# A change to a kernel

A Trainium2 kernel in raw Bass. Each change is traced through the code before it is run; then its result is given, and at the end why.

## The inputs

From the reference program:

~~~python
D_MODEL = 1024
BATCH = 1
SEQ = 256
DEPTH = 2
N_MIXERS = 2
N_A_LAYERS = (DEPTH + 1) // 2
N_B_LAYERS = DEPTH // 2
ATT_HEADS = 16
ATT_KV_HEADS = 4
HEAD_DIM = D_MODEL // ATT_HEADS
GROUP = ATT_HEADS // ATT_KV_HEADS
IDX_HEADS = 8
IDX_DIM = 64
TOPK_MAX = 256
Q_BLOCK = 128
ROPE_THETA = 10000.0
Q_COLS = ATT_HEADS * HEAD_DIM
KV_COLS = ATT_KV_HEADS * HEAD_DIM
IQ_COLS = IDX_HEADS * IDX_DIM
IK_COLS = IDX_DIM
IW_COLS = IDX_HEADS
IN_COLS = Q_COLS + 2 * KV_COLS + IQ_COLS + IK_COLS + IW_COLS
RWKV_HEAD = 64
RWKV_HEADS = D_MODEL // RWKV_HEAD
DECAY_LORA = 64
ICL_LORA = 64
GATE_LORA = 160
LNX_EPS = 64e-5
D_FF = 4 * D_MODEL
NORM_EPS = 1e-6
N_MIXERS_2 = 4
CONV_WIDTH = 3
CONV_DIM = D_MODEL
DIL_WINDOWS = (128, 512, 2048)
DIL_RATES = (1, 4, 16)
DIL_HEADS = 8
DIL_HEAD_DIM = D_MODEL // DIL_HEADS
DIL_DIM = DIL_HEADS * DIL_HEAD_DIM
SWA_HALF = 128
SWA_Q_HEADS = 16
SWA_KV_HEADS = 4
SWA_HEAD_DIM = 64
SWA_DIM = SWA_Q_HEADS * SWA_HEAD_DIM
DIFF_HEADS = 8
def setup_inputs(seed=0):
    out = dict(first_inputs(seed))
    for name, value in second_inputs(seed + 1).items():
        if name != "x":
            out[name + "_2"] = value
    return out
def setup_inputs(seed=0):
    import zlib
    import numpy as np
    out = dict(_drawn_inputs(seed))
    spreads = {}
    factors = {'rwkv_w1': 8.0,
     'rwkv_w2': 8.0,
     'rwkv_a0': 3.184,
     'rwkv_a1': 3.501,
     'rwkv_a2': 3.645,
     'rwkv_k_k': 4.519,
     'rwkv_k_a': 4.311,
     'rwkv_r_k': 3.441,
     'rwkv_lnx_w': 7.426,
     'rwkv_lnx_b': 7.47,
     'norm_g_2': 5.55,
     'final_g_2': 2.829}
    for name, (base, spread) in spreads.items():
        noise = np.random.default_rng([zlib.crc32(name.encode()), seed]).standard_normal(out[name].shape)
        drawn = base * np.exp(spread * noise) if base else spread * noise
        out[name] = __import__('jax').numpy.asarray(drawn.astype(out[name].dtype))
    for name, factor in factors.items():
        out[name] = (out[name] * factor).astype(out[name].dtype)
    return out
~~~

## The kernel

This version passes the check below. Parts that the changes do not touch are left out, as marked.

~~~python
from contextlib import ExitStack
import numpy as np
import concourse.bass as bass
from concourse import mybir
F32 = mybir.dt.float32
F32R = mybir.dt.float32r
BF16 = mybir.dt.bfloat16
ACT = mybir.ActivationFunctionType
ALU = mybir.AluOpType
AX = mybir.AxisListType
P = 128
SEQ = 256
TILES = SEQ // P
D = 1024
# ... lines 15 to 20 left out
BLOCK = 512
PER_BLOCK = 4
RING = 4
# ... lines 24 to 40 left out
FF_STEPS = FF // BLOCK
RN = 64
PAIRS = D // P
CHUNK = 64
CHUNKS = SEQ // CHUNK
DECAY_SCALE = -float(np.exp(-0.5))
LNX_EPS = 64e-5
# ... lines 48 to 51 left out
STREAM = {}
# ... lines 53 to 55 left out
    STREAM[_name] = _at
# ... lines 57 to 69 left out
def shape_constants():
    p = np.arange(P)
    t = np.arange(SEQ)
    ident = np.eye(P, dtype=np.float32)
    row = p[:, None] % CHUNK
    col = np.arange(CHUNK)[None, :]
    strict, incl = row < col, row <= col
# ... lines 77 to 89 stand in the diff
        "rope128": rope_rows(DIL_HD, P)[:, :, dil_order()],
        "unit": (row == col).astype(np.float32),
        "minus_unit": -(row == col).astype(np.float32),
        "own_mask": -(strict & block16).astype(np.float32),
        "cross_mask": -cross_mask.astype(np.float32),
        "key_mask": -strict.astype(np.float32),
# ... lines 96 to 103 left out
    at = dil_order()
    dil = np.zeros((P, TILES, BLOCK))
    for i in range(TILES):
        for g, keys, first in dil_keys(i):
# ... lines 108 to 112 left out
def program(nc, A, out):
    parts, parts_bf = shape_constants()
    with ExitStack() as keep:
# ... lines 116 to 120 left out
        bank = [keep.enter_context(nc.psum_tensor(f"bank{b}", [P, BLOCK], F32)) for b in range(8)]
        raw = sb("raw", [P, RING, GRAN])
        def scope(plan):
            with ExitStack() as s:
                return plan(room(s))
        def scan_temps(t, u):
            return dict(tok=t(f"tok{u}", [P, 8, P]), aw=t(f"aw{u}", [P, 8, 2, CHUNK]), reads=t(f"reads{u}", [P, 8, 2, CHUNK]),
# ... lines 128 to 136 stand in the diff
        n_const = sum(int(np.prod(v.shape[1:])) for v in parts.values())
        n_const_bf = sum(int(np.prod(v.shape[1:])) for v in parts_bf.values())
        const = sb("const", [P, n_const])
        const_bf = sb("const_bf", [P, n_const_bf], BF16)
# ... lines 141 to 149 left out
        per_head = sb("per_head", [P, SEQ])
        view, at = {}, 0
# ... lines 152 to 155 left out
        at = 0
# ... lines 157 to 162 left out
        diag = per_head[:, :].rearrange("p (i t) -> p i t", i=TILES)
        ident, ident_bf, ones, unit = view["ident"], view["ident_bf"], view["ones"], view["unit"]
        rope64 = view["rope64"].rearrange("p (a t) -> p a t", a=2)
        rope128 = view["rope128"].rearrange("p (a t) -> p a t", a=2)
        causal = view["causal"].rearrange("p (i s) -> p i s", i=TILES)
        dil_mask = view["dil_mask"].rearrange("p (i s) -> p i s", i=TILES)
# ... lines 169 to 175 stand in the diff
        xn = scope(xn_plan)
        def mixer_plan(t):
            g2 = t("g2", [GHALF, 2, D])
# ... lines 179 to 185 stand in the diff
            act_hi.append(sb(f"act_hi{u}", [P, KT, SEQ], F32R))
            act_lo.append(sb(f"act_lo{u}", [P, KT, SEQ], F32R))
        def dsa_plan(t):
            return dict(
# ... lines 190 to 242 left out
        R = scope(rwkv_plan)
# ... lines 244 to 248 left out
        def column(first, n=KT):
# ... lines 250 to 258 left out
        loaded = [sem(f"granule_loaded{s}") for s in range(RING)]
        hi_ready, lo_ready, granule_used = sem("hi_ready"), sem("lo_ready"), sem("granule_used")
# ... lines 261 to 282 left out
        hT_edge, shifted, mixed, mix_hi, mix_lo = (sem(n) for n in ("hT_edge", "shifted", "mixed", "mix_hi", "mix_lo"))
        hT_ready, rkv_copied, lora_full, mid_ready = (sem(n) for n in ("hT_ready", "rkv_copied", "lora_full", "mid_ready"))
        kk_made, kk_squared, kk_sums, kk_spread, kk_ready = (sem(n) for n in ("kk_made", "kk_squared", "kk_sums", "kk_spread", "kk_ready"))
        sums_ready, rw_root, rw_inverse = sem("head_sums_ready"), sem("head_roots"), sem("head_inverses")
# ... lines 287 to 291 left out
        glora_full, glora_ready, gain_ready = sem("glora_full"), sem("glora_ready"), sem("gain_ready")
        less_ready = sem("less_k_a_ready")
        b_ready, b_late, operands, operands_late = sem("b_ready"), sem("b_late"), sem("scan_operands"), sem("scan_operands_late")
        bonus_step, late_step, bonus_made, bonus_full, bonus_taken, offset_ready = (sem(n) for n in ("bonus_step", "late_step", "bonus_made", "bonus_full", "bonus_taken", "offset_ready"))
        sc_pe, sc_act, sc_dve = ([sem(f"scan_{w}{u}") for u in range(2)] for w in ("products", "scalar", "vector"))
        chain_full, chain_scaled, chain_ready, y_full, y_ready = (sem(n) for n in ("chain_full", "chain_scaled", "chain_ready", "y_full", "y_ready"))
        y_sq, var_full, spread_full, y_gained, out_step = (sem(n) for n in ("y_sq", "var_full", "spread_full", "y_gained", "out_step"))
# ... lines 299 to 302 left out
        SCAN_TURNS = PAIRS // 4
# ... lines 304 to 314 left out
        MLP_TURN = (4, 5, 0, 1)
        LATE_TURN = (6, 7, 4, 2)
        RKV_TURN = (6, 7, 2, 3)
        KINDS = (1, 0, 2)
# ... lines 319 to 324 stand in the diff
        def turned_units(u):
            return u + max(0, u - KV_HEADS)
        turned_before = turned_units(TILES * KV_HEADS)
        def number(base, k, it, turn=8):
            return base + k if it is None else it * turn + (base + k)
        @block.sync
        def _(sp):
            def load(base, k, src, it=None, turn=8):
                g, slot = number(base, k, it, turn), (base + k) % RING
                if it is not None or g >= RING:
                    sp.wait_ge(lo_ready, g - RING + 1)
# ... lines 336 to 404 left out
        def _(pool):
            def root(n, i):
                pool.wait_ge(sums_full, TILES * n + i + 1)
                pool.tensor_tensor(rstd[:, i:i + 1], total[:, i:i + 1], half_neg[:, i:i + 1], ALU.pow).then_inc(rstd_ready, 1)
# ... lines 409 to 510 left out
                        moved = pool.tensor_scalar(mixer["vT"][:, pair, :], mixer["vT"][:, pair, :], LNX_B[:, pair:pair + 1], None, ALU.add)
                    moved.then_inc(late_step, 1)
                    pool.wait_ge(late_step, 2 + 2 * u + b // 2)
                    pool.tensor_tensor(mixer["vT"][:, at, :], mixer["vT"][:, at, :], glora[:, at, :], ALU.mult).then_inc(offset_ready, 1)
# ... lines 515 to 521 left out
                    pool.tensor_tensor(R["pinv"][:, :, c * CHUNK:(c + 1) * CHUNK], R["y"][:, :, c, :],
                                       mixer["a"][:, :, c * CHUNK:(c + 1) * CHUNK], ALU.mult).then_inc(y_gained, 1)
# ... lines 524 to 542 left out
        def _(act):
            def split_hi(base, k, it=None, turn=8):
                g, slot = number(base, k, it, turn), (base + k) % RING
                lap = (base + k) // RING + 1
                act.wait_ge(loaded[slot], 16 * lap if it is None else it * (16 * turn // RING) + 16 * lap)
                if it is not None or g >= RING:
                    act.wait_ge(granule_used, g - RING + 1)
                act.activation(w_hi[:, slot, :], raw[:, slot, :], ACT.Copy).then_inc(hi_ready, 1)
            def split_block(base, k0, it=None, turn=8):
                for q in range(PER_BLOCK):
                    split_hi(base, k0 + q, it, turn)
# ... lines 554 to 675 left out
            def mlp(l):
# ... lines 677 to 722 left out
                last = FF_STEPS - 1
# ... lines 724 to 730 left out
            def rwkv_in():
                base = STREAM["rkv"]
                def round_mix(j, parts=range(4)):
                    for b in parts:
                        act.wait_ge(mixed, 4 * TO_SPLIT[j] + b + 1)
                        act.activation(act_hi[j % 2][:, 2 * b:2 * b + 2, :], MIXED[TO_SPLIT[j]][:, 2 * b:2 * b + 2, :], ACT.Copy).then_inc(mix_hi, 1)
                def leave(n):
                    act.wait_ge(granule_used, base + PER_BLOCK * (n + 1))
                    c, half = n // 2, n % 2
                    for j in range(2):
                        src = bank[2 * half + j][:, :]
                        if c < 2:
                            at = 4 * half + 2 * j
                            dst, src = R["k" if c == 0 else "rr"][:, at:at + 2, :], src.rearrange("p (k t) -> p k t", k=2)
                            act.activation(dst, src, ACT.Copy).then_inc(rkv_copied, 1)
# ... lines 746 to 777 left out
                def open_gates(half):
                    for pair in range(4 * half, 4 * half + 4):
                        act.wait_ge(lora2_full, 2 * (pair // 2) + 2)
                        src = slice(pair % 2 * SEQ, (pair % 2 + 1) * SEQ)
                        for j, (bias, dst) in enumerate(((W0, less), (A0, mixer["a"]))):
                            sg = act.activation(dst[:, pair, :], bank[4 + 2 * (pair % 4 // 2) + j][:, src], ACT.Sigmoid, bias=bias[:, pair:pair + 1])
                        sg.then_inc(lora2_ready, 1)
# ... lines 785 to 793 left out
                act.activation(R["mid"][LORA:P, :], bank[4][LORA:P, 0:SEQ], ACT.Copy).then_inc(mid_ready, 1)
# ... lines 795 to 817 left out
                for b in range(4):
                    act.wait_ge(glora_full, b + 1)
                    act.activation(glora[:, 2 * b:2 * b + 2, :], bank[b][:, :].rearrange("p (k t) -> p k t", k=2), ACT.Copy).then_inc(glora_ready, 1)
                decays(1)
            def decays(half):
                at = slice(4 * half, 4 * half + 4)
                act.wait_ge(cum_less, half + 1)
                act.activation(R["sg"][:, at, :], less[:, at, :], ACT.Exp, scale=DECAY_SCALE)
                act.activation(R["pinv"][:, at, :], R["cum"][:, at, :], ACT.Exp, scale=-DECAY_SCALE).then_inc(exp_step, 1)
                act.wait_ge(exp_step, 2 * half + 1)
# ... lines 828 to 836 stand in the diff
                    act.activation(mixer["vT"][:, 2 * b:2 * b + 2, :], bank[4 + b][:, :].rearrange("p (k t) -> p k t", k=2), ACT.Copy).then_inc(vT_ready, 1)
            def scan_loop():
                def tiles(b, n=8):
                    return bank[b][:, 0:n * CHUNK].rearrange("p (j t) -> p j t", t=CHUNK)
                def pairs_of(b):
                    return bank[b][:, :].rearrange("p (c s t) -> p c s t", c=CHUNKS, s=2)
                def product(u, it, name):
                    act.wait_ge(sc_pe[u], at_pe(it, name))
                for it in range(SCAN_TURNS):
# ... lines 846 to 850 left out
                    for u in range(2):
                        product(u, it, "square")
                        act.wait_ge(sc_dve[u], at_dve(it, "square_t"))
                        act.activation(scan[u]["n"][:, :, :], tiles(4 * u + 1), ACT.Copy).then_inc(sc_act[u], 1)
                    for u in range(2):
                        product(u, it, "fourth")
                        act.wait_ge(sc_dve[u], at_dve(it, "fourth_t"))
                        act.activation(scan[u]["n"][:, :, :], tiles(4 * u), ACT.Copy).then_inc(sc_act[u], 1)
                    for u in range(2):
                        product(u, it, "eighth")
                        act.activation(scan[u]["m"][:, :, :], tiles(4 * u), ACT.Copy).then_inc(sc_act[u], 1)
                    for u in range(2):
                        product(u, it, "kept")
                        act.activation(scan[u]["aw"][:, :, 0, :], tiles(4 * u + 2), ACT.Copy).then_inc(sc_act[u], 1)
                    for u in range(2):
                        product(u, it, "half")
                        act.activation(scan[u]["n"][:, :, :], tiles(4 * u), ACT.Copy).then_inc(sc_act[u], 1)
                    for u in range(2):
                        product(u, it, "taken")
                        act.activation(scan[u]["aw"][:, :, 1, :], tiles(4 * u + 3), ACT.Copy).then_inc(sc_act[u], 1)
# ... lines 871 to 876 stand in the diff
                        for h, rows in enumerate((slice(0, RN), slice(RN, P))):
                            mv = act.activation(R["uv"][rows, pair, :, h, :], pairs_of(4 * u + 2)[rows, :, 1, :], ACT.Copy)
# ... lines 879 to 884 stand in the diff
                        act.activation(R["y"][:, pair:pair + 2, :, :].rearrange("p a c t -> p (a c) t"), tiles(4 * u), ACT.Copy).then_inc(sc_act[u], 1)
            def rwkv_out():
                SQ = R["sg"]
                def square_y(c):
                    if c:
                        act.wait_ge(y_ready, c)
                    else:
# ... lines 892 to 913 stand in the diff
                    square(xn[:, i, HALVES[n]], spare[i][:, n * BLOCK:(n + 1) * BLOCK], (gained0, gained1)[n][:, i:i + 1], gained, count)
                junk = [act_f[:, 4 * i:4 * i + 4, :].rearrange("p k t -> p (k t)") for i in range(TILES)]
                spare = [act_lo[1][:, 4 * i:4 * i + 4, :].rearrange("p k t -> p (k t)") for i in range(TILES)]
                for i in range(TILES):
# ... lines 918 to 935 left out
                for half in range(2):
                    at = 16 * half
                    split_block(base, at + 4)
                    act.wait_ge(granule_used, base + at + 4)
# ... lines 940 to 950 left out
                    act.wait_ge(granule_used, base + at + 16)
# ... lines 952 to 955 left out
                    for j in range(2):
                        act.wait_ge(conv_y, 2 * half + j + 1)
                        dst = slice(4 * half + 2 * j, 4 * half + 2 * j + 2)
                        act.activation(act_hi[1][:, dst, :], two(C["y"], j), ACT.Copy).then_inc(act_hi_ready, 1)
                split_block(STREAM["conv_out"], 4)
            def dilated():
# ... lines 962 to 973 left out
                with act.Fori(0, 6) as it:
                    for n in range(2):
                        split_block(base, 4 * n + 4, it)
                        act.wait_ge(granule_used, it * 8 + (base + 4 * (n + 1)))
                        for j in range(2):
                            rope_move(it * 4 + (8 + 2 * n + j), 2 * n + j, bank[2 * n + j][:, :], L["xs"], L["rot"], BLOCK, DIL_HD // 2)
                for n in range(4):
# ... lines 981 to 984 left out
                    act.wait_ge(granule_used, base + PER_BLOCK * (13 + n))
                    for i in range(TILES):
                        dst = L["z" if n < 2 else "v"][:, i, n % 2 * BLOCK:(n % 2 + 1) * BLOCK]
                        act.activation(dst, bank[2 * (n % 2) + i][:, :], ACT.Silu if n < 2 else ACT.Copy).then_inc(vz_copied, 1)
# ... lines 989 to 998 left out
                def copy_pT(u):
# ... lines 1000 to 1002 left out
                    act.activation(LA["pT"][:, u % 2, :, :], bank[4 + u % 2][:, 0:SEQ].rearrange("p (s t) -> p s t", s=TILES), ACT.Copy).then_inc(pT_ready_act, 1)
# ... lines 1004 to 1029 left out
        def _(dve):
            def split_lo(base, k, it=None, turn=8):
                g, slot = number(base, k, it, turn), (base + k) % RING
                dve.wait_ge(hi_ready, g + 1)
                dve.tensor_tensor(w_lo[:, slot, :], raw[:, slot, :], w_hi[:, slot, :].bitcast(F32), ALU.subtract).then_inc(lo_ready, 1)
            def split_block(base, k0, it=None, turn=8):
                for q in range(PER_BLOCK):
                    split_lo(base, k0 + q, it, turn)
# ... lines 1038 to 1221 left out
            def mlp(l, following):
# ... lines 1223 to 1241 left out
                last = FF_STEPS - 1
# ... lines 1243 to 1294 left out
            def rwkv_in():
# ... lines 1296 to 1298 left out
                def mix_part(pos, *parts):
                    for b in parts:
# ... lines 1301 to 1304 left out
                        mm.then_inc(mixed, 1)
                def rest_part(j, *parts):
                    for b in parts:
                        dve.wait_ge(mix_hi, 4 * j + b + 1)
                        at = (slice(None), slice(2 * b, 2 * b + 2), slice(None))
                        dve.tensor_tensor(act_lo[j % 2][at], MIXED[TO_SPLIT[j]][at], act_hi[j % 2][at].bitcast(F32), ALU.subtract).then_inc(mix_lo, 1)
# ... lines 1311 to 1313 left out
                def sum_decays(half):
# ... lines 1315 to 1320 left out
                    dve.tensor_tensor(less[:, at, :], R["cum"][:, at, :], less[:, at, :], ALU.subtract).then_inc(cum_less, 1)
                for b in range(4):
                    dve.wait_ge(hT_ready, b + 1)
                    at = slice(2 * b, 2 * b + 2)
                    dve.tensor_tensor(xx[:, at, :], hT[:, at, 0:SEQ], hT[:, at, 1:SEQ + 1], ALU.subtract).then_inc(shifted, 1)
# ... lines 1326 to 1348 left out
                dve.wait_ge(mix_lo, 4)
# ... lines 1350 to 1356 left out
                dve.tensor_tensor(R["raw_kk"], R["k"][:, :, :], K_K.unsqueeze(2).broadcast_to([P, PAIRS, SEQ]), ALU.mult).then_inc(kk_made, 1)
                splits(14, 15)
                dve.wait_ge(mix_lo, 12)
# ... lines 1360 to 1364 left out
                dve.tensor_scalar(per_head[:, :], bank[1][:, 0:SEQ], 1e-24, None, ALU.max).then_inc(sums_ready, 1)
# ... lines 1366 to 1372 left out
                dve.tensor_tensor(mixer["a"][:, at, :], mixer["a"][:, at, :], R["kk"][:, at, :], ALU.mult).then_inc(b_ready, 1)
# ... lines 1374 to 1386 left out
            def means(half):
                dve.wait_ge(rkv_copied, 10 + 2 * half)
                at = slice(4 * half, 4 * half + 4)
                for h, rows in enumerate((slice(RN, P), slice(0, RN))):
                    dve.tensor_reduce(R["v_mean"][rows, at, :].rearrange("p a c -> p (a c)"),
# ... lines 1392 to 1400 stand in the diff
                    for slot, src in ((h, mixer["a"]), (1 - h, R["k"])):
                        dve.tensor_tensor(R["bk"][rows, at, :, slot, :].rearrange("p a c t -> p (a c) t"),
                                          src[rows, at, :].rearrange("p a (c t) -> p (a c) t", t=CHUNK),
                                          R["pinv"][rows, at, :].rearrange("p a (c t) -> p (a c) t", t=CHUNK), ALU.mult)
                dve.tensor_tensor(R["kk"][:, at, :], R["kk"][:, at, :], R["sg"][:, at, :], ALU.mult)
# ... lines 1406 to 1410 left out
            def scan_loop():
# ... lines 1412 to 1417 left out
                for it in range(SCAN_TURNS):
                    def product(u, name):
                        dve.wait_ge(sc_pe[u], at_pe(it, name))
                    def done(u, name):
                        dve.wait_ge(sc_dve[u], at_dve(it, name))
                    def grow(u, name):
                        product(u, name)
                        q = scan[u]["q"][:, :, :]
                        dve.tensor_tensor(q, q, tiles(4 * u + 1), ALU.add).then_inc(sc_dve[u], 1)
                    for u in range(2):
# ... lines 1428 to 1433 left out
                            cut = dve.tensor_tensor(scan[u]["cross"][:, w, :, :], tiles(4 * u), all_tiles(cross_mask[:, w, :]), ALU.mult)
                        cut.then_inc(sc_dve[u], 1)
                        dve.tensor_tensor(q, n, all_tiles(unit), ALU.add).then_inc(sc_dve[u], 1)
                    if it == 0:
                        means(1)
                    for u in range(2):
                        product(u, "square")
                        dve.transpose(scan[u]["m"][:, :, :].rearrange("p j t -> p (j t)"), bank[4 * u + 1][:, :]).then_inc(sc_dve[u], 1)
                        product(u, "keys")
                        dve.tensor_tensor(scan[u]["keys"][:, :, :], tiles(4 * u), all_tiles(key_mask), ALU.mult).then_inc(sc_dve[u], 1)
                        product(u, "reads")
                        for h in range(2):
                            cut = dve.tensor_tensor(scan[u]["reads"][:, :, h, :], tiles(4 * u + 2 + h), all_tiles(read_mask), ALU.mult)
                        cut.then_inc(sc_dve[u], 1)
                    for u in range(2):
# ... lines 1449 to 1451 left out
                        dve.transpose(scan[u]["m"][:, :, :].rearrange("p j t -> p (j t)"), bank[4 * u][:, :]).then_inc(sc_dve[u], 1)
                    for u in range(2):
                        grow(u, "grow2")
                    if it == SCAN_TURNS - 1:
                        for u in range(2):
                            for half in range(2):
# ... lines 1458 to 1460 left out
                                dve.tensor_tensor(mixer["vT"][:, at, :], mixer["vT"][:, at, :], bank[4 * u + 2 + half][:, :].rearrange("p (k t) -> p k t", k=2), ALU.mult).then_inc(bonus_taken, 1)
                    for u in range(2):
                        grow(u, "grow3")
                        done(u, "grow3")
                        dve.transpose(scan[u]["m"][:, :, :].rearrange("p j t -> p (j t)"), scan[u]["q"][:, :, :].rearrange("p j t -> p (j t)")).then_inc(sc_dve[u], 1)
                    for u in range(2):
                        grow(u, "grow4")
                        done(u, "grow4")
                        dve.transpose(scan[u]["m"][:, :, :].rearrange("p j t -> p (j t)"), scan[u]["q"][:, :, :].rearrange("p j t -> p (j t)")).then_inc(sc_dve[u], 1)
# ... lines 1470 to 1475 stand in the diff
                        for h, rows in enumerate(halves):
# ... lines 1477 to 1484 stand in the diff
                        dve.tensor_tensor(r, r, bank[4 * u + 1][:, 0:6 * CHUNK].rearrange("p (a t) -> p a t", a=2), ALU.add).then_inc(sc_dve[u], 1)
                        product(u, "flow")
                        dve.tensor_tensor(R["kk"][:, at, CHUNK:3 * CHUNK].rearrange("p a (c t) -> p a c t", c=2),
                                          bank[4 * u + 2][:, 0:4 * CHUNK].rearrange("p (a c t) -> p a c t", a=2, c=2),
                                          unit.unsqueeze(1).unsqueeze(1).broadcast_to([P, 2, 2, RN]), ALU.add).then_inc(sc_dve[u], 1)
                        dve.tensor_tensor(R["g"][:, at, 0:3, :], bank[4 * u + 3][:, 0:6 * CHUNK].rearrange("p (a c t) -> p a c t", a=2, c=3),
                                          R["pc"][:, at, 0:3].unsqueeze(3).broadcast_to([P, 2, 3, RN]), ALU.mult).then_inc(sc_dve[u], 1)
            def rwkv_out():
                state, G, Y = R["state"], R["g"], R["y"]
                def rows(b):
                    return bank[b][:, :].rearrange("p (a n) -> p a n", a=PAIRS)
                def add_y(c):
                    dve.wait_ge(y_full, c)
                    dve.tensor_tensor(Y[:, :, c, :], Y[:, :, c, :], rows(2 + c % 2), ALU.add).then_inc(y_ready, 1)
                for u in range(2):
# ... lines 1500 to 1505 stand in the diff
                    dve.tensor_tensor(st, rows(c - 1), R["pc"][:, :, c:c + 1].broadcast_to([P, PAIRS, RN]), ALU.mult).then_inc(chain_scaled, 1)
# ... lines 1507 to 1535 stand in the diff
            def conv():
                base = STREAM["conv"]
                dve.wait_ge(mod_ready, 4)
                scale_turned(5, 0, act_f, gain[:, 0, :], f_ready, mod_col[:, 0, 0:KT], LATE_TURN)
                scale_turned(5, 1, act_f, gain[:, 0, :], f_ready, mod_col[:, 0, 0:KT], LATE_TURN)
# ... lines 1541 to 1557 left out
                for half in range(2):
# ... lines 1559 to 1561 left out
                    dve.wait_ge(granule_used, base + at + 8)
# ... lines 1563 to 1578 left out
                    dve.wait_ge(granule_used, base + at + 12)
# ... lines 1580 to 1590 left out
                    for j in range(2):
                        dve.wait_ge(act_hi_ready, 4 * 5 + 2 * half + j + 1)
                        dst = slice(4 * half + 2 * j, 4 * half + 2 * j + 2)
                        dve.tensor_tensor(act_lo[1][:, dst, :], two(C["y"], j), act_hi[1][:, dst, :].bitcast(F32), ALU.subtract).then_inc(act_lo_ready, 1)
# ... lines 1595 to 1673 left out
        def _(pe):
            def token_tile(i, slot, hi, lo, kts, n, dst, first, last):
                for kk, kt in enumerate(kts):
                    at = slice(kk * n, (kk + 1) * n)
                    x_hi, x_lo = hi[:, kt, i * P:(i + 1) * P], lo[:, kt, i * P:(i + 1) * P]
                    begin, end = first and kk == 0, last and kk == len(kts) - 1
                    pe.matmul(dst, x_hi, w_hi[:, slot, at], start=begin, stop=False, skip_group_check=True)
                    pe.matmul(dst, x_hi, w_lo[:, slot, at], start=False, stop=False, skip_group_check=True)
                    mm = pe.matmul(dst, x_lo, w_hi[:, slot, at], start=False, stop=end, skip_group_check=True)
                return mm
            def token_granule(g, slot, hi, lo, kts, n, banks, first, last):
                pe.wait_ge(lo_ready, g + 1)
                for i in range(TILES):
                    mm = token_tile(i, slot, hi, lo, kts, n, banks[i], first, last)
                mm.then_inc(granule_used, 1)
# ... lines 1689 to 1736 left out
            def mlp_turn(l, half):
                for i in range(TILES):
                    pe.wait_ge(x_updated, 8 * l + 2 * half + i + 1)
                    for b in (2 * half, 2 * half + 1):
                        for kk in range(2):
                            kt = 2 * b + kk
                            mm = pe.transpose(bank[MLP_TURN[b]][:, (kk * TILES + i) * P:(kk * TILES + i + 1) * P],
                                              X[:, i, kt * P:(kt + 1) * P], ident)
                        if i == TILES - 1:
                            mm.then_inc(turned, 1)
            def wait_act(s, q):
                pe.wait_ge(act_lo_ready, 4 * s + q + 1)
            def out_linear(name, s, u=0, following=None, by_tile=False):
                for b in range(2):
                    banks = (bank[2 * b][:, :], bank[2 * b + 1][:, :])
                    first = STREAM[name] + PER_BLOCK * b
# ... lines 1753 to 1879 left out
            def mlp(l):
# ... lines 1881 to 1907 left out
                def last_down(it, k0, slot):
# ... lines 1909 to 1913 left out
                    for i in range(TILES):
                        for q in range(PER_BLOCK):
                            mm = down_tile(i, 1, q, (base + k0 + q) % RING, slot, False, True)
                            if i == TILES - 1:
                                mm.then_inc(granule_used, 1)
# ... lines 1919 to 1937 left out
            def mod_gate(n, banks=(5, 3)):
                at = 2 * D + n * BLOCK
                pe.matmul(bank[banks[n]][:, :], ones, M["mod_all"][:, at:at + BLOCK], start=True, stop=True).then_inc(mod_full, 1)
            def rwkv_in():
# ... lines 1942 to 1946 left out
                def lora_decay_and_rate():
                    pe.wait_ge(mod_ready, 4)
                    pe.wait_ge(mixed, 12)
# ... lines 1950 to 1954 left out
                def lora_gate():
                    pe.wait_ge(mixed, 24)
# ... lines 1957 to 1973 left out
                for n in range(6):
# ... lines 1975 to 1980 left out
                    if n == 4:
                        pe.wait_ge(mid_ready, 3)
                        pe.wait_ge(sums_ready, 1)
                    for q in range(PER_BLOCK):
                        if n % 2 == 0:
                            pe.wait_ge(mix_lo, 4 * c + q + 1)
# ... lines 1987 to 1992 left out
                        if n == 4 and q == 1:
                            pe.wait_ge(rw_inverse, 1)
                            pe.wait_ge(lora2_ready, 4)
                            spread(4).then_inc(kk_spread, 1)
                    if n == 1:
                        lora_decay_and_rate()
                    if n == 3:
                        lora_gate()
                        pe.wait_ge(kk_squared, 1)
                        head_sums(1, R["kk_square"]).then_inc(kk_sums, 1)
# ... lines 2003 to 2006 left out
            halves = (slice(0, RN), slice(RN, P))
            def head_sums(b, values, at=slice(0, SEQ)):
                for par in range(2):
# ... lines 2010 to 2020 stand in the diff
                for b in range(4):
                    pe.wait_ge(rkv_copied, 10 + 2 * (b // 2))
                    for j in range(2):
                        at, dst = slice((2 * b + j) * P, (2 * b + j + 1) * P), bank[b][:, j * SEQ:(j + 1) * SEQ]
                        for m in range(2):
                            mm = pe.matmul(dst, mixer["g2"][:, m, at], R["gmid"][:, m, :], start=m == 0, stop=m == 1)
# ... lines 2027 to 2036 left out
            def scan_loop():
                tiles = [(p, c, h) for p in range(2) for c in range(CHUNKS) for h in range(2)]
                for it in range(SCAN_TURNS):
# ... lines 2040 to 2148 left out
                    for u in range(2):
                        def both(p, c, h):
                            return R["uv"][:, 4 * it + 2 * u + p, c, h, :]
                        def keys(p, c, h):
# ... lines 2153 to 2176 left out
            def rwkv_out():
# ... lines 2178 to 2186 left out
                for u in range(2):
                    pe.wait_ge(sc_dve[u], at_dve(SCAN_TURNS - 1, "gain"))
                    pe.wait_ge(sc_act[u], at_act(SCAN_TURNS - 1, "y"))
                for c in range(1, CHUNKS):
                    if c > 1:
                        pe.wait_ge(chain_ready, c - 1)
                    if c < CHUNKS - 1:
                        chunk_products(c - 1, chunk(R["kk"], c), states(c)).then_inc(chain_full, 1)
# ... lines 2195 to 2215 stand in the diff
                turn_scaled(2, xn, LATE_TURN, lambda: mod_columns(1, 0))
                mod_columns(1, 1)
                for half in range(2):
                    for n, (left, count) in enumerate(((conv_x, 1), (conv_t, 1), (conv_b, 1), (conv_z, 2))):
                        if half:
                            pe.wait_ge(left, count)
# ... lines 2222 to 2325 left out
~~~

## The check

Each version is built for the chip and then run in the instruction-level simulator with its race detector on. The run must end, and the outputs must be finite and agree with the reference within bounds. A version can fail by a data race, a semaphore race, a deadlock, NaN or inf, wrong values, a read of memory that it has not written, or a refusal by the build. The simulator fills memory that was never written with NaN and refuses most reads of bytes that still belong to an earlier tile. The race detector takes semaphore waits and drains, with what follows from them, as order. Queue order serves between TensorE's matmuls and transposes, except in the row-tile case below; on another engine it does not order a compute instruction's write after an earlier compute instruction's read, whatever the distance. It also counts as data races, when nothing orders them, two engines on one PSUM bank and 32-partition quadrant, reads included; two matmuls from different row tiles of one tiling mode into one bank and quadrant; and two Pool instructions in which different Q7 cores both read or both write the same 16 partitions, the cores being counted from each operand's start partition. A wait on an engine's compute instruction covers its earlier compute instructions. Most reads of SBUF or PSUM bytes last written under another tensor's name are refused, padding included.

## Change 1, to the kernel above

~~~diff
--- before.py
+++ after.py
@@ -77,13 +77,14 @@
     block16, block32 = (row // 16 == col // 16), (row // 32 == col // 32)
     cross_mask = np.concatenate([strict & block32 & ~block16, strict & ~block32], 1)
     head_ones = np.kron(np.eye(2), np.ones((RN, RN)))
-    in_group = np.arange(P) % 32
+    in_half = np.arange(P) % 64
     head_of = np.zeros((P, 2, 32), np.float32)
-    rows_of = np.zeros((P, 2, P), np.float32)
+    rows_of = np.zeros((P, 2, 2, P), np.float32)
     for par in range(2):
         for h in range(2):
             head_of[h * RN:(h + 1) * RN, par, 2 * par + h] = 1.0
-            rows_of[:, par, h * RN:(h + 1) * RN] = (in_group == 2 * par + h)[:, None]
+            for s in range(2):
+                rows_of[:, s, par, h * RN:(h + 1) * RN] = (in_half == 32 * s + 2 * par + h)[:, None]
     parts = {
         "ident": ident,
         "rope64": rope_rows(HD, P),
@@ -128,9 +129,12 @@
                         cross=t(f"cross{u}", [P, 2, 8, CHUNK]), keys=t(f"keys{u}", [P, 8, CHUNK]),
                         n=t(f"n{u}", [P, 8, CHUNK]), m=t(f"m{u}", [P, 8, CHUNK]), q=t(f"q{u}", [P, 8, CHUNK]))
         def ring_plan(t):
-            temps = scan_temps(t, 1)
-            return temps, t("glora", [P, PAIRS, SEQ])
-        scan_b, glora = scope(ring_plan)
+            temps = dict(cross=t("cross0", [P, 2, 8, CHUNK]), n=t("n0", [P, 8, CHUNK]), m=t("m0", [P, 8, CHUNK]),
+                         aw=t("aw0", [P, 8, 2, CHUNK]), tok=t("tok0", [P, 8, P]))
+            gated = t("glora", [P, PAIRS, SEQ])
+            temps.update(q=t("q0", [P, 8, CHUNK]), keys=t("keys0", [P, 8, CHUNK]), reads=t("reads0", [P, 8, 2, CHUNK]))
+            return temps, gated
+        scan_a, glora = scope(ring_plan)
         w_hi = sb("w_hi", [P, RING, GRAN], F32R)
         w_lo = sb("w_lo", [P, RING, GRAN], F32R)
         X = sb("X", [P, TILES, D])
@@ -169,7 +173,7 @@
         minus_unit, own_mask, key_mask, read_mask, head_ones = (view[n] for n in ("minus_unit", "own_mask", "key_mask", "read_mask", "head_ones"))
         cross_mask = view["cross_mask"].rearrange("p (m t) -> p m t", m=2)
         head_of = view["head_of"].rearrange("p (a h) -> p a h", a=2)
-        rows_of = view["rows_of"].rearrange("p (a m) -> p a m", a=2)
+        rows_of = view["rows_of"].rearrange("p (s a m) -> p s a m", s=2, a=2)
         def xn_plan(t):
             t("xn_under", [P, 3 * KT * SEQ])
             return t("xn", [P, TILES, D])
@@ -179,7 +183,7 @@
             t("act_hi0_lo0_under", [P, 2 * KT * SEQ])
             return dict(g2=g2, vT=t("vT", [P, PAIRS, SEQ]), a=t("a", [P, PAIRS, SEQ]))
         mixer = scope(mixer_plan)
-        scan = [scope(lambda t: scan_temps(t, 0)), scan_b]
+        scan = [scan_a, scope(lambda t: scan_temps(t, 1))]
         act_f = sb("act_f", [P, KT, SEQ])
         act_hi, act_lo = [], []
         for u in range(2):
@@ -319,6 +323,8 @@
         MIX_OF = (1, 3, 4, 0, 2, 5)
         TO_SPLIT = (0, 3, 4)
         HALVES = (slice(0, BLOCK), slice(BLOCK, D))
+        FOURS = (slice(0, 4), slice(4, 8))
+        TOKENS = (slice(0, P), slice(P, SEQ))
         block = keep.enter_context(nc.Block())
         def seen(i):
             return (i + 1) * P
@@ -828,9 +834,9 @@
                 act.activation(R["cum"][:, at, :], R["cum"][:, at, :], ACT.Exp, scale=DECAY_SCALE).then_inc(exp_step, 1)
                 act.wait_ge(exp_step, 2 * half + 2)
                 act.activation(R["pc"][:, at, :], R["cum"][:, at, :].rearrange("p a (c t) -> p a c t", c=CHUNKS)[:, :, :, CHUNK - 1], ACT.Copy).then_inc(decay_ready, 1)
-            def root(count):
+            def root(count, at=slice(0, SEQ)):
                 act.wait_ge(sums_ready, count)
-                act.activation(per_head[:, :], per_head[:, :], ACT.Sqrt).then_inc(rw_root, 1)
+                act.activation(per_head[:, at], per_head[:, at], ACT.Sqrt).then_inc(rw_root, 1)
             def rwkv_mid():
                 for b in range(4):
                     act.wait_ge(vT_full, b + 1)
@@ -871,6 +877,10 @@
                     for u in range(2):
                         product(u, it, "whole")
                         act.activation(scan[u]["n"][:, :, :], tiles(4 * u), ACT.Copy).then_inc(sc_act[u], 1)
+                    if it == SCAN_TURNS - 1:
+                        split_hi(STREAM["rwkv_out"], 0)
+                        product(0, it, "grow5")
+                        split_hi(STREAM["rwkv_out"], 1)
                     for u in range(2):
                         product(u, it, "solved")
                         pair = 4 * it + 2 * u
@@ -879,6 +889,10 @@
                         mv.then_inc(sc_act[u], 1)
                         act.activation(scan[u]["keys"][:, 0:4, :], pairs_of(4 * u + 2)[:, :, 0, :], ACT.Copy).then_inc(sc_act[u], 1)
                     for u in range(2):
+                        if it == SCAN_TURNS - 1 and u == 1:
+                            for q, last in ((2, "solved"), (3, "flow")):
+                                product(0, it, last)
+                                split_hi(STREAM["rwkv_out"], q)
                         product(u, it, "y")
                         act.wait_ge(bonus_step, 2 * it + 2)
                         pair = 4 * it + 2 * u
@@ -892,22 +906,22 @@
                         for u in range(2):
                             act.wait_ge(sc_act[u], at_act(SCAN_TURNS - 1, "y"))
                     act.activation(SQ[:, :, c * CHUNK:(c + 1) * CHUNK], R["y"][:, :, c, :], ACT.Square).then_inc(y_sq, 1)
-                def round_out(b):
-                    act.wait_ge(mixed, 24 + b + 1)
-                    act.activation(act_hi[0][:, 2 * b:2 * b + 2, :], act_f[:, 2 * b:2 * b + 2, :], ACT.Copy).then_inc(mix_hi, 1)
+                def round_out(j):
+                    at = (slice(None), FOURS[j % 2], TOKENS[j // 2])
+                    act.wait_ge(mixed, 24 + j + 1)
+                    act.activation(act_hi[0][at], act_f[at], ACT.Copy).then_inc(mix_hi, 1)
                 act.wait_ge(operands_late, 4)
                 for u in range(2):
                     act.wait_ge(sc_pe[u], at_pe(SCAN_TURNS - 1, "flow"))
                 act.activation(warm[1], ones[:, 0:1], ACT.Sqrt)
-                square_y(0)
-                for c in range(1, CHUNKS):
-                    split_hi(STREAM["rwkv_out"], c - 1)
+                for c in range(CHUNKS - 1):
                     square_y(c)
-                root(2)
-                split_hi(STREAM["rwkv_out"], 3)
-                for b in range(4):
-                    round_out(b)
-                split_block(STREAM["rwkv_out"], 4)
+                root(2, TOKENS[0])
+                square_y(CHUNKS - 1)
+                root(3, TOKENS[1])
+                for j in range(4):
+                    round_out(j)
+                    split_hi(STREAM["rwkv_out"], PER_BLOCK + j)
             def conv():
                 base = STREAM["conv"]
                 def square_gained(i, n, count):
@@ -1392,9 +1406,9 @@
                                       R["uv"][rows, at, :, h, :].rearrange("p a c n -> p (a c) n"), AX.X, ALU.add).then_inc(v_step, 1)
                 dve.wait_ge(v_step, 2 * half + 2)
                 dve.tensor_scalar(R["v_mean"][:, at, :], R["v_mean"][:, at, :], -1.0 / RN, None, ALU.mult).then_inc(v_means, 2)
-            def invert(n):
+            def invert(n, at=slice(0, SEQ)):
                 dve.wait_ge(rw_root, n)
-                dve.reciprocal(per_head[:, :], per_head[:, :]).then_inc(rw_inverse, 1)
+                dve.reciprocal(per_head[:, at], per_head[:, at]).then_inc(rw_inverse, 1)
             def early_operands(u):
                 at = slice(2 * u, 2 * u + 2)
                 for h, rows in enumerate(halves):
@@ -1470,6 +1484,9 @@
                     for u in range(2):
                         done(u, "grow4")
                         grow(u, "grow5")
+                    if it == SCAN_TURNS - 1:
+                        dve.wait_ge(offset_ready, 4)
+                        split_lo(STREAM["rwkv_out"], 0)
                     for u in range(2):
                         product(u, "solved")
                         pair = 4 * it + 2 * u + 1
@@ -1477,8 +1494,12 @@
                             mv = dve.tensor_copy(R["uv"][rows, pair, :, h, :], pairs_of(4 * u + 3)[rows, :, 1, :])
                         mv.then_inc(sc_dve[u], 1)
                         dve.tensor_copy(scan[u]["keys"][:, 4:8, :], pairs_of(4 * u + 3)[:, :, 0, :]).then_inc(sc_dve[u], 1)
+                    if it == SCAN_TURNS - 1:
+                        split_lo(STREAM["rwkv_out"], 1)
                     for u in range(2):
                         at = slice(4 * it + 2 * u, 4 * it + 2 * u + 2)
+                        if it == SCAN_TURNS - 1 and u == 1:
+                            split_lo(STREAM["rwkv_out"], 2)
                         product(u, "carry")
                         dve.wait_ge(bonus_step, 2 * it + 2)
                         r = R["rr"][:, at, CHUNK:SEQ]
@@ -1500,6 +1521,7 @@
                     dve.wait_ge(sc_act[u], at_act(SCAN_TURNS - 1, "y"))
                     dve.wait_ge(sc_dve[u], at_dve(SCAN_TURNS - 1, "gain"))
                 dve.wait_ge(operands_late, 4)
+                split_lo(STREAM["rwkv_out"], 3)
                 for c in range(1, CHUNKS - 1):
                     dve.wait_ge(chain_full, c)
                     st = state[:, c - 1, :, :]
@@ -1507,29 +1529,40 @@
                     dve.wait_ge(chain_scaled, c)
                     dve.tensor_tensor(st, st, G[:, :, c, :], ALU.add).then_inc(chain_ready, 1)
                     add_y(c)
+                def variance(half):
+                    at = TOKENS[half]
+                    dve.wait_ge(var_full, half + 1)
+                    dve.tensor_scalar(per_head[:, at], bank[6 + half][:, at], 1.0 / RN, LNX_EPS, ALU.mult, ALU.add).then_inc(sums_ready, 1)
+                def weigh_out(j):
+                    at = (slice(None), FOURS[j % 2], TOKENS[j // 2])
+                    dve.wait_ge(spread_full, j // 2 + 1)
+                    dve.wait_ge(y_gained, 2 * (j // 2) + 2)
+                    dve.tensor_tensor(act_f[at], R["pinv"][at], bank[4 + j][:, :].rearrange("p (k t) -> p k t", k=4), ALU.mult).then_inc(out_step, 1)
+                def offset_out(j):
+                    at = (slice(None), FOURS[j % 2], TOKENS[j // 2])
+                    dve.wait_ge(out_step, j + 1)
+                    dve.tensor_tensor(act_f[at], act_f[at], mixer["vT"][at], ALU.add).then_inc(mixed, 1)
+                def rest_out(j):
+                    at = (slice(None), FOURS[j % 2], TOKENS[j // 2])
+                    dve.wait_ge(mix_hi, 12 + j + 1)
+                    dve.tensor_tensor(act_lo[0][at], act_f[at], act_hi[0][at].bitcast(F32), ALU.subtract).then_inc(mix_lo, 1)
+                variance(0)
                 add_y(CHUNKS - 1)
-                for q in range(2):
-                    split_lo(STREAM["rwkv_out"], q)
-                dve.wait_ge(var_full, 2)
-                dve.tensor_scalar(per_head[:, :], bank[4][:, 0:SEQ], 1.0 / RN, LNX_EPS, ALU.mult, ALU.add).then_inc(sums_ready, 1)
+                invert(2, TOKENS[0])
+                variance(1)
                 dve.wait_ge(offset_ready, 4)
-                dve.wait_ge(gain_ready, 1)
-                split_lo(STREAM["rwkv_out"], 2)
-                invert(2)
-                split_lo(STREAM["rwkv_out"], 3)
-                def rest_out(b):
-                    at = (slice(None), slice(2 * b, 2 * b + 2), slice(None))
-                    dve.wait_ge(mix_hi, 12 + b + 1)
-                    dve.tensor_tensor(act_lo[0][at], act_f[at], act_hi[0][at].bitcast(F32), ALU.subtract).then_inc(mix_lo, 1)
-                dve.wait_ge(y_gained, CHUNKS)
-                for b in range(4):
-                    at = slice(2 * b, 2 * b + 2)
-                    dve.wait_ge(spread_full, 1)
-                    dve.tensor_tensor(act_f[:, at, :], R["pinv"][:, at, :], bank[4 + b][:, :].rearrange("p (k t) -> p k t", k=2), ALU.mult).then_inc(out_step, 1)
-                    dve.wait_ge(out_step, b + 1)
-                    dve.tensor_tensor(act_f[:, at, :], act_f[:, at, :], mixer["vT"][:, at, :], ALU.add).then_inc(mixed, 1)
-                    if b:
-                        rest_out(b - 1)
+                weigh_out(0)
+                offset_out(0)
+                weigh_out(1)
+                rest_out(0)
+                invert(3, TOKENS[1])
+                offset_out(1)
+                rest_out(1)
+                weigh_out(2)
+                offset_out(2)
+                weigh_out(3)
+                rest_out(2)
+                offset_out(3)
                 rest_out(3)
                 split_block(STREAM["rwkv_out"], 4)
                 take_out("rwkv_out", "mlp1")
@@ -2010,11 +2043,18 @@
                     for g in range(4):
                         mm = pe.matmul(bank[b][32 * g:32 * g + 32, at], head_of[:, par, :], values[:, 2 * g + par, at], start=par == 0, stop=par == 1)
                 return mm
+            def spread_tile(i):
+                for s in range(2):
+                    for par in range(2):
+                        for w in range(2):
+                            group = slice(64 * w, 64 * w + 64)
+                            mm = pe.matmul(bank[4 + 2 * i + w][:, (2 * s + par) * P:(2 * s + par + 1) * P], rows_of[group, s, par, :], per_head[group, TOKENS[i]], start=True, stop=True)
+                return mm
             def spread(first):
                 for par in range(2):
                     for g in range(4):
                         group = slice(32 * g, 32 * g + 32)
-                        mm = pe.matmul(bank[first + g][:, par * SEQ:(par + 1) * SEQ], rows_of[group, par, :], per_head[group, :], start=True, stop=True)
+                        mm = pe.matmul(bank[first + g][:, par * SEQ:(par + 1) * SEQ], rows_of[group, g % 2, par, :], per_head[group, :], start=True, stop=True)
                 return mm
             def rwkv_mid():
                 pe.wait_ge(g2_loaded, 16)
@@ -2195,21 +2235,34 @@
                     if c > 2:
                         pe.wait_ge(y_ready, c - 2)
                     chunk_products(2 + c % 2, states(c), chunk(R["rr"], c)).then_inc(y_full, 1)
-                for half in range(2):
-                    pe.wait_ge(y_sq, 2 * half + 2)
-                    head_sums(4, R["sg"], slice(half * P, (half + 1) * P)).then_inc(var_full, 1)
+                    if c == 2:
+                        pe.wait_ge(y_sq, 2)
+                        head_sums(6, R["sg"], TOKENS[0]).then_inc(var_full, 1)
+                for c in range(2, CHUNKS):
+                    pe.wait_ge(y_sq, c + 1)
+                    sums = head_sums(7, R["sg"], slice(c * CHUNK, (c + 1) * CHUNK))
+                sums.then_inc(var_full, 1)
                 pe.wait_ge(rw_inverse, 2)
-                spread(4).then_inc(spread_full, 1)
+                spread_tile(0).then_inc(spread_full, 1)
                 pe.wait_ge(y_ready, CHUNKS - 1)
                 for n in range(2):
-                    for q in range(PER_BLOCK):
-                        if n == 0:
-                            pe.wait_ge(mix_lo, 12 + q + 1)
-                        g = STREAM["rwkv_out"] + PER_BLOCK * n + q
-                        token_granule(g, g % RING, act_hi[0], act_lo[0], (2 * q, 2 * q + 1), BLOCK,
-                                      (bank[2 * n][:, :], bank[2 * n + 1][:, :]), q == 0, q == PER_BLOCK - 1)
-                        if n == 1 and q == 0:
-                            mlp_turn(1, 0)
+                    for i in range(TILES if n == 0 else 1):
+                        for q in range(PER_BLOCK):
+                            g = STREAM["rwkv_out"] + PER_BLOCK * n + q
+                            if n == 0:
+                                pe.wait_ge(mix_lo, 12 + 2 * i + q // 2 + 1)
+                                pe.wait_ge(lo_ready, g + 1)
+                                mm = token_tile(i, g % RING, act_hi[0], act_lo[0], (2 * q, 2 * q + 1), BLOCK, bank[i][:, :], q == 0, q == PER_BLOCK - 1)
+                                if i == TILES - 1:
+                                    mm.then_inc(granule_used, 1)
+                                elif q == 0:
+                                    pe.wait_ge(rw_inverse, 3)
+                                    spread_tile(1).then_inc(spread_full, 1)
+                            else:
+                                token_granule(g, g % RING, act_hi[0], act_lo[0], (2 * q, 2 * q + 1), BLOCK,
+                                              (bank[2][:, :], bank[3][:, :]), q == 0, q == PER_BLOCK - 1)
+                                if q == 0:
+                                    mlp_turn(1, 0)
             def conv():
                 base = STREAM["conv"]
                 hi, lo = act_hi[0], act_lo[0]
~~~

### Trace

1. Hunks in order.
 - `rows_of` becomes [P,2,2,P], built from `in_half`.
 - `ring_plan` now holds unit 0's temps, with `glora` in the middle. `scan` swaps its units.
 - `FOURS` and `TOKENS` are added.
 - `root` and `invert` take a column slice.
 - ACT's `scan_loop` gains `split_hi` of granules 0 to 3 in the last turn.
 - `round_out(j)` now covers four pairs by 128 tokens. ACT's tail becomes squares, two roots, then `round_out(j)` with `split_hi(.., PER_BLOCK + j)`.
 - DVE's `scan_loop` gains `split_lo` of 0, 1 and 2, with 3 in `rwkv_out`. The DVE tail is rewritten and its `gain_ready` wait removed.
 - PE: `spread_tile` is new, `spread` takes the extra index, variance moves to banks 6 and 7, and the output product runs tile by tile in block 0.

2. Does `spread` still pick the same rows? For group g, p%64 = 32*(g%2)+r, and the test `32 * s + 2 * par + h` with s = g%2 leaves r = 2*par+h, as before. `spread_tile` at w, s, par picks row 64w+32s+2par+h, which is pair 4w+2s+par, and puts it in bank 4+2i+w at column block 2s+par. `weigh_out(j)` reads bank 4+j with k=4, pairs `FOURS[j%2]`, tokens `TOKENS[j//2]`, so j = 2i+w matches. Row tiles w=0 and w=1 write different banks, so no row-tile conflict arises.

3. Ring bytes, in fp32 elements. cross 0-1024, n and m to 2048, aw to 3072, tok to 4096; glora to 6144; q and keys to 7168; reads to 8192. With granules of 2 x 512 = 1024, `w_hi` slots 0 to 3 lie on cross0, n0/m0, aw0 and tok0. `w_lo` slots 0 and 1 lie on glora, slot 2 on q0/keys0, slot 3 on reads0 (if the stream base is a multiple of 4, which the ring of four-granule blocks implies).

4. Are the early `split_hi` writes ordered? Slot 0 follows `product(u, it, "whole")` for both units, slot 1 follows `product(0, it, "grow5")`, slot 2 follows "solved" and slot 3 follows "flow". DVE reads both bank 4u+2 and bank 4u+3 after the flow wait alone, so flow is evidently the last increment for a unit. The exact PE operands of "solved" and "whole" are in lines left out, so slots 0 and 2 rest on unseen lines.

5. `split_lo(0)` overwrites glora after `dve.wait_ge(offset_ready, 4)`, which covers the printed Pool read `glora[:, at, :]`. The removed `gain_ready` wait may have guarded another glora reader; its producer is left out, so nothing follows from it. `split_lo(2)` comes after `product(0, "flow")` on DVE, and `split_lo(3)` later still.

6. Variance. PE at c=2 waits y_sq 2 and fills bank 6 columns 0:128. Then c=2 and c=3 fill bank 7 columns 128:256, with a `start` clear that removes bits and not data, as the Trainium skill's page on PSUM states. `variance(0)` raises sums_ready to 2, `root(2)` raises rw_root to 2, and `invert(2)` raises rw_inverse to 2. `square_y(3)` waits y_ready 3, raised by `add_y(3)`, which sits ahead of `invert(2)` on DVE. Then var_full 2, sums_ready 3 and `root(3)` follow. This chain closes.

7. Banks 6 and 7 are rewritten by `spread_tile(1)` after `pe.wait_ge(rw_inverse, 3)`. `invert(3)` stands behind both `variance` reads on DVE, so that order holds.

8. DVE tail: `weigh_out(0)` and `offset_out(0)` raise mixed to 25, and `weigh_out(1)` runs. `rest_out(0)` waits mix_hi 13. `round_out(0)` on ACT waits mixed 25 and raises mix_hi from 12 to 13. `rest_out(0)` then raises mix_lo to 13. `invert(3)` and `offset_out(1)` run, giving mixed 26, and `rest_out(1)` waits mix_hi 14.

9. Does ACT reach `round_out(1)`? Between it and `round_out(0)` stands `split_hi(STREAM["rwkv_out"], PER_BLOCK + 0)`. With base B, g = B+4, and the printed body says `act.wait_ge(granule_used, g - RING + 1)`, which is B+1. That is the release of granule B, the first granule of this same output product.

10. Who raises granule_used to B+1? All earlier granules give B; `leave` counts the same way with `base + PER_BLOCK * (n + 1)`. In block 0 the new PE code increments only under `if i == TILES - 1`. The i=0 loop runs first over q = 0 to 3, with waits `12 + 2 * i + q // 2 + 1`: 13, 13, 14, 14. The i=1 loop starts with mix_lo 15.

11. Running it: PE does i=0, q=0 at mix_lo 13, then `spread_tile(1)` at rw_inverse 3 (reached, step 8), then q=1. At q=2 it waits mix_lo 14, which needs `rest_out(1)`. That needs mix_hi 14, hence `round_out(1)`. ACT is stopped ahead of it on granule_used B+1, which PE signals only at i=1, q=0, after mix_lo 15. Even that value needs `rest_out(2)` and `round_out(2)`, also behind the stopped `split_hi`.

12. Can another increment break the cycle? The other printed increments of granule_used belong to earlier or later streams. Block 1's `token_granule` is behind PE's stop. The old code placed `split_block(STREAM["rwkv_out"], 4)` after all four `round_out` calls, when granule release needed nothing further from ACT. The old release was also per granule over both tiles. The cycle ACT, PE, DVE, ACT is closed by waits alone and does not depend on timing.

13. Remaining places: block 1's single pass uses banks 2 and 3 after y_ready 3, and `mlp_turn(1, 0)` writes banks 4 and 5 after mix_lo 16. Neither adds a fault.

14. Weighing: the glora question of step 5 and the overlay order of step 4 are at most possible races on unseen lines. The stop in step 11 is certain on every schedule. The forecast is a deadlock in the RWKV output, with ACT on granule_used B+1, PE on mix_lo 14 and DVE on mix_hi 14.

Verdict before the run: it deadlocks (chance of passing: 3 in 100).

### Result

The version deadlocked.

~~~text
DeadlockException: Deadlock detected!
simulate(): machine quiescent with 8 timeline(s) still parked — deadlock:
  Core 0: PE waits for DVE, DVE waits for ACT, ACT waits for PE.
  The program has branches, so an instruction said to be still to come may never run.
  Core 0: PE is stuck at I-7584 (EventSemaphore, just before kernel.py:1713): mix_lo (Sem177) is 13 and must be >= 14. DVE I-3222 (TensorTensor, kernel.py:1548) would add 1, but DVE is stuck at it; 2 more instructions would add to it.
  Core 0: DVE is stuck at I-3222 (TensorTensor, kernel.py:1548): mix_hi (Sem176) is 13 and must be >= 14. ACT I-1605 (Activation, kernel.py:912) would add 1, but comes 1 instruction after I-1603, where ACT is stuck; 2 more instructions would add to it.
  Core 0: ACT is stuck at I-1603 (Activation, kernel.py:556): granule_used (Sem106) is 112 and must be >= 113. PE I-7606 (Matmult, kernel.py:1715) would add 1, but comes 20 instructions after I-7584, where PE is stuck; 103 more instructions would add to it.
  Core 0: PL is stuck at I-722 (DMACopy, kernel.py:425): x_updated (Sem133) is 8 and must be >= 12. DVE I-3246 (TensorTensor, kernel.py:1127) would add 1, but comes 13 instructions after I-3222, where DVE is stuck; 17 more instructions would add to it.
  Core 0: SP is stuck at I-254 (DMACopy, kernel.py:345): lo_ready (Sem105) is 116 and must be >= 117. DVE I-3238 (TensorTensor, kernel.py:1048) would add 1, but comes 9 instructions after I-3222, where DVE is stuck; 99 more instructions would add
~~~

## Trying a fix

Step 11 found this cycle: PE at mix_lo 13 of 14, DVE at mix_hi 13 of 14, ACT at granule_used 112 of 113. The repair must put every `round_out` ahead of the first release wait. Moving ACT's splits keeps PE's tile order.

~~~diff
--- before.py
+++ after.py
@@ -922,5 +922,5 @@
                 for j in range(4):
                     round_out(j)
-                    split_hi(STREAM["rwkv_out"], PER_BLOCK + j)
+                split_block(STREAM["rwkv_out"], 4)
             def conv():
                 base = STREAM["conv"]
~~~

ACT can now raise mix_hi to 16 with nothing needed from granule_used, so DVE raises mix_lo to 16 and PE releases granules 113 to 116 in tile 1. The later splits then find their counts, and no total changes. Left are faults that the stop may have hidden: the overlay of unit 1's scan buffers, later tile writes, and the dropped `gain_ready` wait, whose producer is left out. They weigh less than the closed chain. Chance of passing: 85 in 100.

The patched version passed the check.

The pass confirms that the cycle was the fault and that it hid no second one from the check; the patched version was not run on a chip. It cures the fault and gives up the interleaving of the later splits with the roundings. "The repair must put every `round_out` ahead" is false: granule_used 113 needs mix_lo 15, so `round_out(0)` to `round_out(2)` suffice, and `round_out(3)` may follow that split. "Granules 113 to 116" is wrong too: 113 to 116 are the counts that granule_used reaches, and the granules released are 112 to 115.

## Why change 1 failed

The rule is in the code: `split_hi` of a later granule holds ACT at `act.wait_ge(granule_used, g - RING + 1)` until PE has released the granule in that slot, so nothing that the release needs may stand behind it on ACT. Before the change, all four roundings preceded the splits of granules 4 to 7 of the stream. After it, `round_out(1)` and `round_out(2)` stand behind the first of these splits, while PE releases the slot only in tile 1, after mix_lo 15, which needs both. A chip would hang too (not run): the Trainium skill's page on debugging hangs names unsatisfiable semaphore waits as a cause.

The trace in hindsight. The forecast of a deadlock was right. Step 11 decided it, with steps 9 and 10 supplying the two waits.

Steps 4 and 5 rested on left-out lines: the PE operands of "solved" and "whole", and what `gain_ready` guarded. The patched version keeps those splits and leaves that wait out, so the check found no race there; that settles nothing about the chip. The condition in step 3, that the stream base is a multiple of 4, holds, since 112 is.

To carry over. When a product is reordered to run tile by tile, find the new point where each ring slot is released, then check that no engine waits for that release before it has produced everything that the work up to the release still needs.
